# A change to a kernel

A Trainium2 kernel in Tile. Each change is traced through the code before it is run; then its result is given, and at the end why.

## The inputs

From the reference program:

~~~python
D_MODEL = 1024
BATCH = 1
SEQ = 512
DEPTH = 1
N_MEM = 256
A_HEADS = 4
A_HEAD_DIM = 64
A_V_DIM = 2 * A_HEAD_DIM
B_GROUPS = ((128, 1), (512, 4), (2048, 16))
B_HEADS_PER_GROUP = 4
B_HEAD_DIM = 128
C_HEADS = 4
C_HEAD_DIM = 128
N_BRANCHES = 3
BRANCH_WIDTH = 512
D_FF = -(-8 * D_MODEL // (3 * 256)) * 256
Q_BLOCK = 128
EPS = 1e-6
ALIBI_MAX_BIAS = 8.0
A_QK_COLS = A_HEADS * 2 * A_HEAD_DIM
A_V_COLS = A_HEADS * A_V_DIM
B_COLS = len(B_GROUPS) * B_HEADS_PER_GROUP * B_HEAD_DIM
C_Q_COLS = C_HEADS * C_HEAD_DIM
IN_SIZES = (A_QK_COLS, A_QK_COLS, A_V_COLS, B_COLS, B_COLS, B_COLS, C_Q_COLS)
D_IN = sum(IN_SIZES)
DEPTH_2 = 2
CHUNK = 64
D_MIX = D_MODEL
D_A = D_MIX // 2
D_B = D_MIX - D_A
HGRN_KDIM = 128
HGRN_HEADS = D_A // HGRN_KDIM
HGRN_VDIM = D_A // HGRN_HEADS
POOL_WINDOWS = (2, 4, 8, 16)
POOL_GROUPS = len(POOL_WINDOWS)
POOL_CH = D_B // POOL_GROUPS
D_IN_2 = 4 * D_A + D_B
D_FF_2 = ((8 * D_MODEL // 3) + 127) // 128 * 128
XA_HEADS = 4
def setup_inputs(seed=0):
    out = dict(first_inputs(seed))
    for name, value in second_inputs(seed + 1).items():
        if name != "x":
            out[name + "_2"] = value
    return out
def setup_inputs(seed=0):
    import zlib
    import numpy as np
    out = dict(_drawn_inputs(seed))
    spreads = {}
    factors = {'b_gate': 8.0,
     'a_q_norm': 4.396,
     'a_k_norm': 4.758,
     'a_lambda_k1': 8.0,
     'a_lambda_q2': 8.0,
     'a_subln': 4.902,
     'b_q_norm': 8.0,
     'b_k_norm': 8.0,
     'mem_norm': 8.0,
     'c_q_norm': 8.0,
     'c_k_norm': 8.0,
     'norm_ffn': 2.847,
     'xa_norm_2': 5.387,
     'mem_norm_2': 3.686,
     'ffn2_norm_2': 4.833}
    for name, (base, spread) in spreads.items():
        noise = np.random.default_rng([zlib.crc32(name.encode()), seed]).standard_normal(out[name].shape)
        drawn = base * np.exp(spread * noise) if base else spread * noise
        out[name] = __import__('jax').numpy.asarray(drawn.astype(out[name].dtype))
    for name, factor in factors.items():
        out[name] = (out[name] * factor).astype(out[name].dtype)
    return out
~~~

## The kernel

This version passes the check below. Parts that the changes do not touch are left out, as marked.

~~~python
from contextlib import ExitStack
import numpy as np
import concourse.bass as bass
import concourse.tile as tile
from concourse import mybir
F32 = mybir.dt.float32
F32R = mybir.dt.float32r
U32 = mybir.dt.uint32
I32 = mybir.dt.int32
U8 = mybir.dt.uint8
AF = mybir.ActivationFunctionType
ALU = mybir.AluOpType
AX = mybir.AxisListType
T, D, F, M = 512, 1024, 2816, 256
FT = F // 128
EPS = 1e-6
NEG = -1.0e30
FGROUPS = ((0, 8), (8, 8), (16, 6))
POOLW = (2, 4, 8, 16)
COLS = [
    ("norm_mix", 8), ("mem_norm", 8), ("norm_ffn", 8), ("b_gate", 24),
    ("a_q_norm", 1), ("a_k_norm", 1), ("a_subln", 1), ("b_q_norm", 1), ("b_k_norm", 1),
# ... lines 23 to 27 left out
COL = {}
NCOL = 0
# ... lines 30 to 32 left out
def wstat(w):
    k, m = w.shape
    return np.ascontiguousarray(
        w.reshape(k // 128, 128, m // 128, 128).transpose(2, 1, 0, 3)
    ).reshape(m // 128, 128, k)
def wmov(w):
    k, m = w.shape
    return np.ascontiguousarray(w.reshape(k // 128, 128, m).transpose(1, 0, 2)).reshape(128, -1)
# ... lines 41 to 85 left out
def constants():
# ... lines 87 to 111 left out
    return {
        "bias_a": ba, "bias_b": bb, "masks": mk.reshape(128, 448), "cinv": ci,
        "ident": np.eye(128, dtype=np.float32),
    }
class Job:
    def __init__(self, gen):
        self.gen, self.done, self.res = gen, False, None
    def step(self):
        try:
            return next(self.gen)
        except StopIteration as e:
            self.done, self.res = True, e.value
            return 0.0
class Jobs:
    def __init__(self):
        self.queue, self.late = [], []
    def add(self, gen):
        j = Job(gen)
        self.queue.append(j)
        return j
    def defer(self, after, gen):
        j = Job(gen)
        self.late.append([after, j])
        return j
    def step(self):
        if self.late and (self.late[0][0] <= 0 or not self.queue):
            j = self.late.pop(0)[1]
            while not j.done:
                j.step()
            return 0.0
        if not self.queue:
            return None
        j = self.queue[0]
        t = j.step()
        if j.done:
            self.queue.pop(0)
        for l in self.late:
            l[0] -= t
        return t
    def pump(self, us):
        while us > 0:
            t = self.step()
            if t is None:
                return
            us -= t
    def need(self, *jobs):
        for j in jobs:
            while not j.done:
                self.step()
    def weave(self, gen, scale=1.0):
        while True:
            try:
                gap = next(gen)
            except StopIteration as e:
                return e.value
            self.pump(gap * scale)
class Builder:
    def __init__(self, ctx, tc, t, out, dbg=None, plan=None):
        self.tc, self.nc, self.t, self.out, self.dbg = tc, tc.nc, t, out, dbg or {}
        p = lambda name, bufs, **k: ctx.enter_context(tc.tile_pool(name=name, bufs=bufs, **k))
        PS = bass.MemoryType.PSUM
        self.const = p("const", 1)
        self.wpool = p("wpool", 3)
        self.s4 = p("s4", S4)
        self.wk = p("wk", 2)
        self.st = p("st", 4)
        self.jobs = Jobs()
        self.plan, self.used, self.fetched = plan, [], []
        self.keep = p("dram", 1, space=bass.MemoryType.DRAM).tile([2, 8, 128, 512], F32, name="keep")
        self.pmm = p("pmm", 4, space=PS)
        self.po = p("po", 1, space=PS)
        self.ps = p("ps", 3, space=PS)
    def pair(self, name):
        return self.s4.tile([128, 2, 512], F32R, tag="s4", name=name)
    def f4(self, name, shape=(128, 1024)):
        return self.s4.tile(list(shape), F32, tag="s4", name=name)
    def r4(self, name, shape=(128, 1024)):
        return self.s4.tile(list(shape), F32R, tag="s4", name=name)
    def zt(self, name):
        return self.wk.tile([128, 1024], F32, tag="z", name=name, bufs=NZ)
    def ptile(self, name, shape):
        return self.wk.tile(list(shape), F32R, tag="pt", name=name, bufs=NPT)
    def f2(self, name, n=512):
        return self.wk.tile([128, 528], F32, tag="f2", name=name, bufs=NF2)[:, :n]
    def stat(self, name, n=16):
        return self.st.tile([128, n], F32, tag="stat", name=name, bufs=16)
    def astat(self, name):
        return self.st.tile([128, 16], F32, tag="astat", name=name, bufs=8)
    def bank(self, name, n=512):
        return self.pmm.tile([128, n], F32, tag="mm", name=name)
    def sbank(self, name, n=512):
        return self.ps.tile([128, n], F32, tag="ps", name=name)
    def col(self, name, i=0):
        c = COL[name] + i
        return self.cols[:, c:c + 1]
    def split(self, hi, lo, src, scale=None):
        nc = self.nc
        if scale is None:
            nc.scalar.copy(hi, src)
            nc.vector.tensor_tensor(lo, src, hi.bitcast(F32), op=ALU.subtract)
        else:
            nc.scalar.activation(hi, src, AF.Copy, scale=scale)
            nc.vector.scalar_tensor_tensor(lo, src, scale, hi.bitcast(F32), op0=ALU.mult, op1=ALU.subtract)
    def mm3(self, out, ah, al, bh, bl, start, stop):
        mm = self.nc.tensor.matmul
        mm(out, ah, bh, start=start, stop=False)
        mm(out, ah, bl, start=False, stop=False)
        mm(out, al, bh, start=False, stop=stop)
    def wload(self, name, *idx, cols=None):
        key = (name, idx, cols)
        self.used.append(key)
        if self.plan is None:
            return self.wfetch(key)
        n = len(self.used)
        assert self.plan[n - 1] == key
        while len(self.fetched) < min(n + AHEAD, len(self.plan)):
            self.fetched.append(self.wfetch(self.plan[len(self.fetched)]))
        return self.fetched[n - 1]
    def wfetch(self, key):
# ... lines 231 to 237 left out
        raw = self.wpool.tile([128, 1024], F32, tag="wraw", name="wraw", bufs=WRAW)
        hi = self.wpool.tile([128, 1024], F32R, tag="whi", name="whi", bufs=WHL)
        lo = self.wpool.tile([128, 1024], F32R, tag="wlo", name="wlo", bufs=WHL)
# ... lines 241 to 243 left out
    def rsqrt(self, y, v, n):
        nc = self.nc
        h = self.stat("rs_h")[:, :n]
        t = self.stat("rs_t")[:, :n]
        nc.vector.tensor_scalar(h, v, -0.5, None, op0=ALU.mult)
        nc.vector.tensor_scalar(y.bitcast(U32), v.bitcast(U32), 1, None, op0=ALU.logical_shift_right)
        nc.vector.tensor_scalar(y.bitcast(I32), y.bitcast(I32), -1, 0x5F3759DF, op0=ALU.mult, op1=ALU.add)
        for _ in range(3):
            nc.vector.tensor_tensor(t, y, y, op=ALU.mult)
            nc.vector.tensor_tensor(t, t, h, op=ALU.mult)
            nc.vector.scalar_tensor_tensor(y, t, 1.5, y, op0=ALU.add, op1=ALU.mult)
    def colsum_rsqrt(self, sq, nt, ones):
        nc = self.nc
        ps = self.sbank("ms")
        for b in range(nt):
            nc.tensor.matmul(ps[:, b:b + 1], sq[:, b * 128:(b + 1) * 128], ones, start=True, stop=True)
        v = self.stat("ms_v")[:, :nt]
        nc.vector.tensor_scalar(v, ps[:, :nt], EPS, None, op0=ALU.add)
        r = self.st.tile([128, 4], F32, tag="rt", name="rt", bufs=6)
        self.rsqrt(r[:, :nt], v, nt)
        return r
    def bcast(self, r, nt):
        nc = self.nc
        ps = self.sbank("bc")
        for b in range(nt):
            nc.tensor.matmul(ps[:, b * 128:(b + 1) * 128], r[:, b:b + 1].to_broadcast([128, 128]), self.ident,
                             start=True, stop=True)
        o = self.wk.tile([128, 512], F32, tag="rb", name="rb", bufs=2)
        nc.scalar.copy(o[:, :nt * 128], ps[:, :nt * 128])
        return o
    def sumsq(self, xs, n, add=None):
        nc = self.nc
        add = add or nc.gpsimd
        acc = self.f2("acc", n)
        for k in range(8):
            if k == 0:
                nc.scalar.activation(acc, xs[k], AF.Square)
            else:
                s = self.f2("sq")[:, :n]
                nc.scalar.activation(s, xs[k], AF.Square)
                add.tensor_tensor(acc, acc, s, op=ALU.add)
        return acc
    def gained(self, xs, norm, off, n=512):
# ... lines 287 to 292 left out
        else:
            for k in range(0, 8, 2):
                h = self.s4.tile([128, 2, 2, n], F32R, tag="s4", name=f"m{k}")
# ... lines 296 to 299 left out
    def prep(self, xs, norm, off=0):
        h = self.gained(xs, norm, off)
        r = self.colsum_rsqrt(self.sumsq(xs, 512), 4, self.onesD)
        return h, r, self.bcast(r, 4)
    def gemm_fm(self, out, w, hs, order=None, base=0, start=True, stop=True):
        order = order or range(len(hs))
        wh, wl = w
        for n, k in enumerate(order):
            s = slice((base + k) * 128, (base + k + 1) * 128)
            self.mm3(out, wh[:, s], wl[:, s], hs[k][0], hs[k][1],
                     start=start and n == 0, stop=stop and n == len(order) - 1)
    def gemm_tm(self, outs, wsrc, n, hs):
        mm = self.nc.tensor.matmul
        step = 2
# ... lines 314 to 324 left out
    def load_x(self):
        xs = self.xtiles("x")
        for k in range(8):
            self.nc.sync.dma_start(out=xs[k], in_=self.t["x"][k])
        return xs
    def xtiles(self, name):
        ts = [self.f4(name, (128, 2, 512)) for _ in range(4)]
        return [ts[k // 2][:, k % 2] for k in range(8)]
    def dump(self, name, aps):
        if name in self.dbg:
            for n, ap in enumerate(aps):
                self.nc.sync.dma_start(out=self.dbg[name][n], in_=ap)
    def setup(self):
        nc, t = self.nc, self.t
        c = self.const
        self.ident = c.tile([128, 128], F32, name="ident")
        self.cols = c.tile([128, NCOL], F32, name="cols")
        nc.scalar.dma_start(out=self.cols, in_=t["cols"])
        nc.scalar.dma_start(out=self.ident, in_=t["ident"])
        self.cinv = c.tile([128, 64], F32, name="cinv")
        self.masks = c.tile([128, 576], U8, name="masks")
        self.ones = c.tile([128, 128], F32, name="ones")
        nc.vector.memset(self.ones, 1.0)
        self.onesD = c.tile([128, 1], F32, name="onesD")
        nc.vector.memset(self.onesD, 1.0 / D)
        self.ones128 = c.tile([128, 1], F32, name="ones128")
        nc.vector.memset(self.ones128, 1.0 / 128)
        self.one = self.ones[:, 0:1]
        d = c.tile([128, 48], F32, name="derived")
        self.gqa, self.gsub, self.gqb, self.gqc, self.nlam = (d[:, n:n + 1] for n in range(5))
# ... lines 355 to 358 left out
        self.bgh = c.tile([128, 24], F32, name="bgh")
        b = COL["b_gate"]
        nc.vector.tensor_scalar(self.bgh, self.cols[:, b:b + 24], 0.5, None, op0=ALU.mult)
        self.hnh = c.tile([128, 8], F32, name="hnh")
# ... lines 363 to 365 left out
    def setup_lam(self):
        nc, d = self.nc, self.d
        l = COL["a_lambda_q1"]
        pr = d[:64, 8:10]
        nc.vector.tensor_tensor(pr[:, 0:1], self.cols[:64, l:l + 1], self.cols[:64, l + 1:l + 2], op=ALU.mult)
        nc.vector.tensor_tensor(pr[:, 1:2], self.cols[:64, l + 2:l + 3], self.cols[:64, l + 3:l + 4], op=ALU.mult)
        ps = self.sbank("lam")
        nc.tensor.matmul(ps[:, :2], self.ones[:64], pr, start=True, stop=True)
        nc.scalar.activation(d[:, 10:12], ps[:, :2], AF.Exp)
        nc.vector.tensor_scalar(self.nlam, d[:, 10:11], d[:, 11:12], 0.2, op0=ALU.subtract, op1=ALU.add)
        nc.vector.tensor_scalar(self.nlam, self.nlam, -1.0, None, op0=ALU.mult)
    def setup_lb(self):
# ... lines 378 to 383 left out
        c = self.const.tile([128, 12, 4], F32, name="lbt")
        l = COL["lb_logits_2"]
        a0, a1 = self.cols[:, l:l + 4], self.cols[:, l + 4:l + 8]
        mx, e0, e1, s, r, lb, om, ln1, ln2, g, df, w = (c[:, n] for n in range(12))
# ... lines 388 to 400 left out
        for src, dst in ((lb, ln1), (om, ln2)):
# ... lines 402 to 406 left out
        self.om, self.lnlb, self.lnom, self.lndf = om, ln1, ln2, df
# ... lines 408 to 428 left out
    def headnorm(self, R, nseg, w):
        nc = self.nc
        sq = self.f4("sqr")
        n = nseg * w
        nc.gpsimd.tensor_tensor(sq[:, :n], R, R, op=ALU.mult)
        v = self.stat("hn_v")[:, :nseg]
        nc.vector.tensor_reduce(v, sq[:, :n].rearrange("p (a b) -> p a b", a=nseg), axis=AX.X, op=ALU.add)
        nc.vector.tensor_scalar(v, v, 1.0 / w, EPS, op0=ALU.mult, op1=ALU.add)
        f = self.stat("hn_f")[:, :nseg]
        self.rsqrt(f, v, nseg)
        r3 = R.rearrange("p (a b) -> p a b", a=nseg)
        nc.vector.tensor_tensor(r3, r3, f[:, :, None].to_broadcast([128, nseg, w]), op=ALU.mult)
    def unit(self, u, h, r, gq, gk, seg):
        nc = self.nc
        b = [self.bank("pu", 384) for _ in range(4)]
        yield from self.gemm_tm(b, ("units", u), 384, h)
        R = self.f4("R", (128, 4, 256))
        v = self.pair("v")
        for tt in range(4):
            ts = slice(tt * 128, tt * 128 + 128)
            nc.scalar.activation(R[:, tt], b[tt][:, :256], AF.Copy, scale=r[:, tt:tt + 1])
            self.split(v[:, 0, ts], v[:, 1, ts], b[tt][:, 256:], r[:, tt:tt + 1])
        self.headnorm(R.rearrange("p a b -> p (a b)"), 1024 // seg, seg)
        def late():
            out = []
            for e, g in ((0, gq), (1, gk)):
                ps = self.sbank("tr")
                for tt in range(4):
                    nc.tensor.transpose(ps[:, tt * 128:(tt + 1) * 128], R[:, tt, e * 128:(e + 1) * 128], self.ident)
                qk = self.pair("qk")
                self.split(qk[:, 0], qk[:, 1], ps, g)
                out.append(qk)
            yield 0.5
            return out
        j = self.jobs.defer(9.0, late())
        return j, v
    def unit_res(self, job):
        self.jobs.need(job)
        late, v = job.res
        self.jobs.need(late)
        return late.res[0], late.res[1], v
    def unit_rms_fm(self, po, dst, gcol, extra=None):
        nc = self.nc
        sq = self.f2("osq")
        nc.scalar.activation(sq, po, AF.Square)
        yield 1.0
        r = self.colsum_rsqrt(sq, 4, self.ones128)
        yield 2.0
        rb = self.bcast(r, 4)
        o = self.f2("on")
        nc.vector.scalar_tensor_tensor(o, po, gcol, rb, op0=ALU.mult, op1=ALU.mult)
        if extra is not None:
            nc.gpsimd.tensor_tensor(o, o, extra, op=ALU.mult)
        self.split(dst[:, 0], dst[:, 1], o)
    def staged(self, n, *stages):
        for t in range(n + len(stages) - 1):
            for i in range(len(stages) - 1, -1, -1):
                if 0 <= t - i < n:
                    yield stages[i](t - i)
    def attn_a(self, hd, u):
        nc = self.nc
        q, k, v = u
        bias = self.f4("bias")
        nc.sync.dma_start(out=bias[:, :896], in_=self.t["bias_a"][hd])
        po = self.po.tile([128, 512], F32, tag="po", name="po")
        zs, pts = {}, {}
        def scores(r):
# ... lines 496 to 498 left out
            for c in range(2):
                cp = slice(c * 64, c * 64 + 64)
                s = self.sbank("s")
                self.mm3(s, q[cp, 0, qs], q[cp, 1, qs], k[cp, 0], k[cp, 1], True, True)
                nc.vector.tensor_tensor_reduce(
                    out=z[:, c * 512:(c + 1) * 512], in0=s, in1=bias[:, (3 - r) * 128:(3 - r) * 128 + 512],
                    scale=1.0, scalar=-3.0e38, op0=ALU.add, op1=ALU.max, accum_out=m[:, c:c + 1])
            nc.vector.tensor_scalar(m[:, 2:4], m[:, 0:2], -1.0, None, op0=ALU.mult)
            for c in range(2):
# ... lines 508 to 514 left out
        def turn(r):
            z = zs.pop(r)
            if r % 2 == 0:
                pts[r // 2] = self.ptile("pt", (128, 2, 4, 256))
            pt, c = pts[r // 2], slice(r % 2 * 128, r % 2 * 128 + 128)
            tr = self.sbank("tr")
            for kt in range(4):
                ks = slice(kt * 128, kt * 128 + 128)
                nc.tensor.transpose(tr[:, ks], z[:, ks], self.ident)
            self.split(pt[:, 0, :, c], pt[:, 1, :, c], tr.rearrange("p (a b) -> p a b", a=4))
            return 1.0
        def pv(r):
            if r % 2 == 0:
                return 0.0
            qs = slice((r - 1) * 128, (r + 1) * 128)
            pt = pts.pop(r // 2)
            for kt in range(4):
                ks = slice(kt * 128, kt * 128 + 128)
                self.mm3(po[:, qs], v[:, 0, ks], v[:, 1, ks], pt[:, 0, kt], pt[:, 1, kt], kt == 0, kt == 3)
            return 1.0
        yield from self.staged(4, scores, turn, pv)
        o = self.pair("oa")
        yield from self.unit_rms_fm(po, o, self.gsub)
        return o[:, 0], o[:, 1]
    def attn_b(self, j, us):
        nc = self.nc
        bias = self.f4("bias")
        nc.sync.dma_start(out=bias[:, :896], in_=self.t["bias_b"][j, :, :896])
        bias2 = self.f2("bias2", 256)
        nc.sync.dma_start(out=bias2, in_=self.t["bias_b"][j, :, 896:])
        po = self.po.tile([128, 512], F32, tag="po", name="po")
        (q1, k1, v1), (q2, k2, v2), (q3, k3, v3) = us
        zs, pts, p2s = {}, {}, {}
        def scores(r):
            qs = slice(r * 128, r * 128 + 128)
            z = zs[r] = self.zt("z")
            m = self.astat("m")
            s1, s2 = self.sbank("s1"), self.sbank("s2", 256)
            self.mm3(s1, q1[:, 0, qs], q1[:, 1, qs], k1[:, 0], k1[:, 1], True, True)
            self.mm3(s2[:, :128], q2[:, 0, qs], q2[:, 1, qs], k2[:, 0, qs], k2[:, 1, qs], True, True)
            self.mm3(s2[:, 128:], q3[:, 0, qs], q3[:, 1, qs], k3[:, 0, qs], k3[:, 1, qs], True, True)
            nc.vector.tensor_tensor_reduce(
                out=z[:, :512], in0=s1, in1=bias[:, (3 - r) * 128:(3 - r) * 128 + 512],
                scale=1.0, scalar=-3.0e38, op0=ALU.add, op1=ALU.max, accum_out=m[:, 0:1])
            nc.vector.tensor_tensor_reduce(
                out=z[:, 512:768], in0=s2, in1=bias2,
                scale=1.0, scalar=-3.0e38, op0=ALU.add, op1=ALU.max, accum_out=m[:, 1:2])
            nc.vector.tensor_scalar(m[:, 2:3], m[:, 0:1], m[:, 1:2], -1.0, op0=ALU.max, op1=ALU.mult)
            nc.scalar.activation(z[:, :768], z[:, :768], AF.Exp, bias=m[:, 2:3], accum_out=m[:, 3:4])
# ... lines 564 to 566 left out
        def turn(r):
            z = zs.pop(r)
            if r % 2 == 0:
                pts[r // 2] = self.ptile("pt", (128, 2, 4, 256))
            pt, c = pts[r // 2], slice(r % 2 * 128, r % 2 * 128 + 128)
            p2 = p2s[r] = self.wk.tile([128, 2, 256], F32R, tag="pt2", name="pt2", bufs=3)
# ... lines 573 to 579 left out
        def pv(r):
# ... lines 581 to 588 left out
            for rr in (r - 1, r):
                p2 = p2s.pop(rr)
                qs = slice(rr * 128, rr * 128 + 128)
                for e, v in ((0, v2), (1, v3)):
                    c = slice(e * 128, e * 128 + 128)
                    self.mm3(po[:, qs], v[:, 0, qs], v[:, 1, qs], p2[:, 0, c], p2[:, 1, c], False, rr == r and e == 1)
            return 1.0
        yield from self.staged(4, scores, turn, pv)
        o = self.pair("ob")
        self.split(o[:, 0], o[:, 1], po)
        return o[:, 0], o[:, 1]
    def attn_mem(self, score, pvs, sc=None):
        nc = self.nc
        z = self.zt("z")
        m = self.astat("m")
        z3 = z.rearrange("p (a b) -> p a b", a=4)
        for qp in range(2):
            s = self.sbank("s")
            for e in range(2):
                score(s[:, e * 256:(e + 1) * 256], 2 * qp + e)
            q2 = slice(2 * qp, 2 * qp + 2)
            nc.vector.tensor_reduce(m[:, q2], s.rearrange("p (a b) -> p a b", a=2), axis=AX.X, op=ALU.max)
            if sc is None:
                nc.vector.tensor_scalar(m[:, 4 + 2 * qp:6 + 2 * qp], m[:, q2], -1.0, None, op0=ALU.mult)
            else:
                nc.vector.scalar_tensor_tensor(m[:, 4 + 2 * qp:6 + 2 * qp], m[:, q2], -1.0, sc[:, q2],
                                               op0=ALU.mult, op1=ALU.mult)
            for e in range(2):
                qt = 2 * qp + e
                nc.scalar.activation(z[:, qt * 256:(qt + 1) * 256], s[:, e * 256:(e + 1) * 256], AF.Exp,
                                     bias=m[:, 4 + qt:5 + qt], scale=1.0 if sc is None else sc[:, qt:qt + 1],
                                     accum_out=m[:, 8 + qt:9 + qt])
            nc.vector.reciprocal(m[:, 12 + 2 * qp:14 + 2 * qp], m[:, 8 + 2 * qp:10 + 2 * qp])
            for qt in (2 * qp, 2 * qp + 1):
                nc.vector.tensor_scalar(z3[:, qt], z3[:, qt], m[:, 12 + qt:13 + qt], None, op0=ALU.mult)
            yield 1.0
        yield 1.0
        pt = self.ptile("pt", (128, 2, 2, 512))
        for mt in range(2):
            tr = self.sbank("tr")
            for qt in range(4):
                nc.tensor.transpose(tr[:, qt * 128:(qt + 1) * 128], z3[:, qt, mt * 128:(mt + 1) * 128], self.ident)
            self.split(pt[:, 0, mt], pt[:, 1, mt], tr)
            yield 1.0
        outs = []
        for vt in pvs:
            po = self.po.tile([128, 512], F32, tag="po", name="po")
            for mt in range(2):
                self.mm3(po, vt[mt][0], vt[mt][1], pt[:, 0, mt], pt[:, 1, mt], mt == 0, mt == 1)
            o = self.pair("om")
            self.split(o[:, 0], o[:, 1], po)
            outs.append((o[:, 0], o[:, 1]))
            yield 1.0
        return outs
    def load_mem(self, src):
        ms = []
        for k in range(0, 8, 4):
            m = self.f4("mem", (128, 4, 256))
            for e in range(4):
                self.nc.sync.dma_start(out=m[:, e], in_=src[k + e])
                ms.append(m[:, e])
        return ms
    def gate_pre(self, g, d, h, rb, th):
        pg = self.bank("pg")
        wg = self.wload("wgate", g * 8 + d)
        self.gemm_fm(pg, wg, h, order=range(4), stop=False)
        yield 2.6
        self.gemm_fm(pg, wg, h, order=range(4, 8), start=False)
        tg = self.f2("tg")
        self.nc.vector.tensor_tensor(tg, pg, rb, op=ALU.mult)
        self.nc.scalar.activation(th, tg, AF.Tanh, bias=self.bgh[:, g * 8 + d:g * 8 + d + 1], scale=0.5)
        yield 2.6
    def gate(self, g, d, o, h, rb, acc, first, th=None):
        nc = self.nc
        if th is None:
            th = self.f2("th")
            yield from self.gate_pre(g, d, h, rb, th)
        pb = self.bank("pb")
        self.gemm_fm(pb, self.wload("wbranch", g, d), o)
        a = acc[d // 2][:, d % 2]
        if first:
            nc.vector.scalar_tensor_tensor(a, th, 1.0, pb, op0=ALU.add, op1=ALU.mult)
        else:
            tb = self.f2("tb")
            nc.vector.scalar_tensor_tensor(tb, th, 1.0, pb, op0=ALU.add, op1=ALU.mult)
            nc.gpsimd.tensor_tensor(a, a, tb, op=ALU.add)
        yield 2.6
    def block1(self):
        nc, t, J = self.nc, self.t, self.jobs
# ... lines 678 to 684 left out
        K = self.f4("K", (128, 2, 512))
# ... lines 686 to 698 left out
        for hp in range(2):
# ... lines 700 to 705 left out
            self.split(kp[:, 0], kp[:, 1], ps, self.col("c_k_norm"))
            ck.append(kp)
        r = self.colsum_rsqrt(self.sumsq(xs, 512), 4, self.onesD)
        rb = self.bcast(r, 4)
# ... lines 710 to 713 left out
        for e in range(2):
            R = self.f4("Rq", (128, 2, 512))
            for n in range(2):
                tt = 2 * e + n
                nc.scalar.activation(R[:, n], b[tt], AF.Copy, scale=r[:, tt:tt + 1])
            self.headnorm(R.rearrange("p a b -> p (a b)"), 8, 128)
            Rs.append(R)
        gk = self.col("a_k_norm")
        ua = [J.add(self.unit(n, h, r, self.gqa, gk, 64)) for n in range(2)]
        self.setup_lam()
        J.pump(10.0)
        def attn_c(i):
            ps = self.sbank("tr")
            for tt in range(4):
                nc.tensor.transpose(ps[:, tt * 128:(tt + 1) * 128], Rs[tt // 2][:, tt % 2, i * 128:(i + 1) * 128], self.ident)
            cq = self.pair("cq")
            self.split(cq[:, 0], cq[:, 1], ps, self.gqc)
            kp, ko = ck[i // 2], (i % 2) * 256
            yield 1.0
            def score(out, qt):
                qs = slice(qt * 128, qt * 128 + 128)
                self.mm3(out, cq[:, 0, qs], cq[:, 1, qs], kp[:, 0, ko:ko + 256], kp[:, 1, ko:ko + 256], True, True)
            vs = slice(i * 128, i * 128 + 128)
            return (yield from self.attn_mem(score, [[(v[:, 0, vs], v[:, 1, vs]) for v in cv]]))
        oc, oa, ob = [], [], []
        for i in range(4):
            oc += J.weave(attn_c(i), GC)
        acc = [self.f4("acc", (128, 2, 512)) for _ in range(4)]
        gates = lambda g, d, o, first, th=None: J.add(self.gate(g, d, o, h, rb, acc, first, th))
        ubs = {}
        unit_b = lambda n: J.add(self.unit(4 + n, h, r, self.gqb, self.col("b_k_norm"), 128))
        for n in range(4):
            u = self.unit_res(ua[n])
            gates(2, 2 * n, oc, True)
            if n < 2:
                ua.append(J.add(self.unit(n + 2, h, r, self.gqa, gk, 64)))
            else:
                ubs[n - 2] = unit_b(n - 2)
            gates(2, 2 * n + 1, oc, True)
            oa.append(J.weave(self.attn_a(n, u), GA))
        ubs[2] = unit_b(2)
        ths, ga, pre = [], iter(range(8)), iter(range(8))
        def th_next():
            d = next(pre)
            if d % 2 == 0:
                self.tp = self.f4("th", (128, 2, 512))
            ths.append(self.tp[:, d % 2])
            J.add(self.gate_pre(1, d, h, rb, ths[d]))
        for j in range(4):
            for _ in range((3, 2, 3, 0)[j]):
                gates(0, next(ga), oa, False)
            if j == 3:
                th_next()
                th_next()
            us = [self.unit_res(ubs[3 * j + g]) for g in range(3)]
            if j < 3:
                for g in range(3):
                    ubs[3 * j + 3 + g] = unit_b(3 * j + 3 + g)
            else:
                for _ in range(4):
                    th_next()
            ob.append(J.weave(self.attn_b(j, us), GB))
        self.dump("oa", [a[0].bitcast(F32) for a in oa])
        self.dump("ob", [a[0].bitcast(F32) for a in ob])
        self.dump("oc", [a[0].bitcast(F32) for a in oc])
        ah = []
        for d in range(8):
            J.need(gates(1, d, ob, False, ths[d] if d < len(ths) else None))
            p = self.pair("ah")
            self.split(p[:, 0], p[:, 1], acc[d // 2][:, d % 2])
            ah.append((p[:, 0], p[:, 1]))
        xn = self.xtiles("xn")
        for d in range(8):
            xo = self.f2("xo")
            nc.sync.dma_start(out=xo, in_=t["x"][d])
            p = self.bank("po")
            self.gemm_fm(p, self.wload("wout", d), ah)
            v = lambda a: a.rearrange("p (r s) -> p r s", r=4)
# ... lines 792 to 794 left out
    def mix(self, xs, l):
# ... lines 796 to 800 left out
        Q = [self.f4("Q") for _ in range(2)]
        Z = [self.f4("Z") for _ in range(2)]
        P = [None, None]
        for dst, m0 in ((Z, 4), (Q, 0)):
# ... lines 805 to 808 left out
        L = [self.f4("L") for _ in range(2)]
        K = [self.f4("K") for _ in range(2)]
# ... lines 811 to 818 left out
        P = Z
# ... lines 820 to 834 left out
        J = self.jobs
        V, G, ob = [None] * 4, [None] * 2, [None] * 4
        def values():
            b = [self.bank("pi") for _ in range(4)]
            yield from self.gemm_tm(b, ("wmixi", l), 512, h)
            for n in range(4):
                v = V[n] = self.pair("v")
                self.split(v[:, 0], v[:, 1], b[n], r[:, n:n + 1])
        def gate(m):
            if m % 2 == 0:
                G[m // 2] = self.f4("G")
            p = self.bank("pg")
            wg = self.wload("wmix", l, 8 + m)
            self.gemm_fm(p, wg, h, order=range(4), stop=False)
            yield 2.6
            self.gemm_fm(p, wg, h, order=range(4, 8), start=False)
            tg, th = self.f2("tg"), self.f2("th")
            tt(tg, p, rb, op=ALU.mult)
            act(th, tg, AF.Tanh, scale=0.5)
            stt(G[m // 2][:, (m % 2) * 512:(m % 2 + 1) * 512], th, 1.0, tg, op0=ALU.add, op1=ALU.mult)
            yield 2.6
# ... lines 856 to 859 left out
        def pool(j):
# ... lines 861 to 869 left out
            tt(u[:, 16:], p, rb, op=ALU.mult)
            cur, step = u, 1
            for n in range(j + 1):
                nx = pads[1 + n % 2]
                lo = 2 * step - 1
                nc.gpsimd.tensor_tensor(nx[:, lo:], cur[:, lo:], cur[:, lo - step:528 - step], op=ALU.add)
                cur, step = nx, 2 * step
            y = self.f2("y")
            stt(y, cur[:, 16:], 1.0 / win, u[:, 16:], op0=ALU.mult, op1=ALU.subtract)
            tt(cur[:, 16:32], cur[:, 16:32], self.cinv[:, j * 16:(j + 1) * 16], op=ALU.mult)
            tt(y[:, :16], cur[:, 16:32], u[:, 16:32], op=ALU.subtract)
            yp = self.pair("yp")
            self.split(yp[:, 0], yp[:, 1], y)
            yield 2.6
            def late():
                p = self.bank("pp")
                ws = slice(j * 128, j * 128 + 128)
                self.mm3(p, wp[:, 0, ws], wp[:, 1, ws], yp[:, 0], yp[:, 1], True, True)
                o = self.pair("ob")
                self.split(o[:, 0], o[:, 1], p, self.col("pool_scale_2", l * 4 + j))
                ob[j] = (o[:, 0], o[:, 1])
                yield 0.7
            return J.defer(8.0, late())
        jv = J.add(values())
        jg = [J.add(gate(m)) for m in range(4)]
        jp = [J.add(pool(j)) for j in range(3)]
        jm = J.add(self.mem_prep(l))
        jp.append(J.add(pool(3)))
        jkv = J.add(self.mem_kv(l, jm))
        oa = []
        for e in range(2):
            oa += J.weave(self.hgrn(e, Q[e], K[e], P[e], V, G, l, jv, jg), GH)
        J.need(jv, *jg, *jp)
        J.need(*[j.res for j in jp])
        J.need(jkv)
        self.dump(f"oa_{l}", [a[0].bitcast(F32) for a in oa])
        self.dump(f"ob_{l}", [a[0].bitcast(F32) for a in ob])
        return oa + ob, jkv.res
    def mix_out(self, o, l):
        nc = self.nc
        xs = self.xtiles("x")
        for d in range(8):
            xo = self.f2("xo")
            nc.sync.dma_start(out=xo, in_=self.keep[l, d])
            p = self.bank("pd")
            self.gemm_fm(p, self.wload("wout2", l, d), o, order=(4, 5, 6, 7, 0, 1, 2, 3))
            nc.vector.tensor_tensor(xs[d], p, xo, op=ALU.add)
        return xs
    def hgrn(self, e, q, k, P, V, Gs, l, jv, jg):
        nc = self.nc
        act, tt = nc.scalar.activation, nc.vector.tensor_tensor
        S = self.f4("S")
        nc.gpsimd.memset(S, 0.0)
        AT = self.zt("AT").rearrange("p (a b) -> p a b", a=8)
# ... lines 924 to 928 left out
        qh, ql = (self.wk.tile([128, 1024], F32R, tag="z", name=n, bufs=NZ) for n in ("qh", "ql"))
        self.split(qh, ql, q)
        for c in range(2):
            ps = self.sbank("dg")
            for b in range(4):
                s = slice((c * 4 + b) * 128, (c * 4 + b + 1) * 128)
# ... lines 935 to 938 left out
        def halves(a, hs):
            v = a.rearrange("p (g c) -> p g c", c=2 * hs)
            return v[:, :, :hs], v[:, :, hs:]
        X = []
        for n in range(9):
# ... lines 944 to 965 left out
            if n < 7:
                for b in range(8):
                    s, c = slice(b * 128, b * 128 + 128), slice(b * 64, b * 64 + 64)
                    self.mm3(ps[:, c], kk[0][:, s], kk[1][:, s], qc[:, 0, c], qc[:, 1, c], True, True)
                at = AT.rearrange("p a (g c) -> p a g c", c=2 * hs)[:, :, :, hs:]
                mk = self.masks[:, None, n * 64:(n + 1) * 64].to_broadcast([128, 8, 64])
                nc.vector.copy_predicated(at, mk.rearrange("p a (g c) -> p a g c", c=hs),
                                          ps.rearrange("p (a g c) -> p a g c", a=8, c=hs))
            elif n == 7:
                for b in range(4):
                    s = slice(b * 128, b * 128 + 128)
                    self.mm3(ps[:, s], kc[:, 0, s], kc[:, 1, s], qc[:, 0, s], qc[:, 1, s], True, True)
                x = self.pair("x1")
                self.split(x[:, 0], x[:, 1], ps)
                X.append(x)
            else:
                for c in range(2):
                    if c:
                        ps = self.sbank("lv")
                    for b in range(2):
                        s, ts = slice(c * 256 + b * 128, c * 256 + b * 128 + 128), slice(c * 256, c * 256 + 256)
                        self.mm3(ps[:, b * 256:(b + 1) * 256], kc[:, 0, s], kc[:, 1, s], qc[:, 0, ts], qc[:, 1, ts],
                                 True, True)
                    x = self.pair("x2")
                    self.split(x[:, 0], x[:, 1], ps)
                    X.append(x)
            if n < 8:
                G_ = 1024 // (2 * hs)
                nc.gpsimd.tensor_tensor(Sl, Sl, Pr[:, :, hs - 1:hs].to_broadcast([128, G_, hs]), op=ALU.add)
                tt(Pr, Pr, Pl[:, :, hs - 1:hs].to_broadcast([128, G_, hs]), op=ALU.add)
            yield 1.0
        ah, al = self.r4("ah", (128, 8, 128)), self.r4("al", (128, 8, 128))
        self.split(ah, al, AT)
        self.jobs.need(jv)
        yield 1.0
        outs = []
        for c in range(2):
            po = self.po.tile([128, 512], F32, tag="po", name="po")
            vs = slice((2 * e + c) * 128, (2 * e + c + 1) * 128)
            for b in range(4):
                bs = slice(b * 128, b * 128 + 128)
                x1 = slice((2 * c + b // 2) * 128, (2 * c + b // 2 + 1) * 128)
                src = [(b, ah[:, 4 * c + b], al[:, 4 * c + b])]
                if b % 2:
                    src.append((b - 1, X[0][:, 0, x1], X[0][:, 1, x1]))
                if b >= 2:
                    for n in range(2):
                        x2 = slice(n * 256 + (b - 2) * 128, n * 256 + (b - 1) * 128)
                        src.append((n, X[1 + c][:, 0, x2], X[1 + c][:, 1, x2]))
                for n, (sb, hi, lo) in enumerate(src):
                    self.mm3(po[:, bs], V[sb][:, 0, vs], V[sb][:, 1, vs], hi, lo, n == 0, n == len(src) - 1)
            o = self.pair("oh")
            n = l * 4 + 2 * e + c
            self.jobs.need(jg[2 * e + c])
            yield from self.unit_rms_fm(po, o, self.hnh[:, n:n + 1], Gs[e][:, c * 512:(c + 1) * 512])
            outs.append((o[:, 0], o[:, 1]))
        return outs
    def mem_stats(self):
        nc = self.nc
        mem = self.load_mem(self.t["mem2"])
        r = self.colsum_rsqrt(self.sumsq(mem, M), 2, self.onesD)
        self.rm2 = self.const.tile([128, 2], F32, name="rm2")
        nc.vector.tensor_copy(self.rm2, r[:, :2])
        self.rmb2 = self.const.tile([128, 256], F32, name="rmb2")
        nc.vector.tensor_copy(self.rmb2, self.bcast(r, 2)[:, :256])
    def mem_prep(self, l):
        mem = self.load_mem(self.t["mem2"])
        yield 0.0
        return self.gained(mem, "mem_norm_2", l * 8, M)
    def mem_kv(self, l, jm):
        nc, t = self.nc, self.t
        mg = jm.res
        ks = []
        for m in range(8):
            if m % 2 == 0:
                kp = self.pair("xk")
            p = self.bank("pk", 256)
            wk = self.wload("xwk", l, m)
            self.gemm_fm(p, wk, mg, order=range(4), stop=False)
            yield 1.3
            self.gemm_fm(p, wk, mg, order=range(4, 8), start=False)
            tk = self.f2("tk", 256)
            nc.vector.tensor_tensor(tk, p, self.rmb2, op=ALU.mult)
            c = slice((m % 2) * 256, (m % 2) * 256 + 256)
            self.split(kp[:, 0, c], kp[:, 1, c], tk)
            ks.append((kp[:, 0, c], kp[:, 1, c]))
            yield 1.3
        vs = [[None, None], [None, None]]
# ... lines 1054 to 1061 left out
    def xattn(self, xs, kv, l):
# ... lines 1063 to 1066 left out
        sc = self.st.tile([128, 4], F32, tag="sc", name="sc", bufs=2)
        nc.vector.tensor_scalar(sc, r, 1.0 / 16, None, op0=ALU.mult)
        J = self.jobs
        def query(m):
            p = self.bank("pq")
            wq = self.wload("xwq", l, m)
            self.gemm_fm(p, wq, h, order=range(4), stop=False)
            yield 2.6
            self.gemm_fm(p, wq, h, order=range(4, 8), start=False)
            q = self.pair("xq")
            self.split(q[:, 0], q[:, 1], p)
            yield 2.6
            return q
        jq = [J.add(query(m)) for m in range(8)]
        J.pump(15.0)
        os = []
        for i in range(4):
            J.need(*jq[2 * i:2 * i + 2])
            qs = [j.res for j in jq[2 * i:2 * i + 2]]
            def score(out, qt, qs=qs, i=i):
                s = slice(qt * 128, qt * 128 + 128)
                for c in range(2):
                    self.mm3(out, qs[c][:, 0, s], qs[c][:, 1, s], ks[2 * i + c][0], ks[2 * i + c][1], c == 0, c == 1)
            pvs = []
            for c in range(2):
                o = slice((i % 2) * 256 + c * 128, (i % 2) * 256 + c * 128 + 128)
                pvs.append([(vs[mt][i // 2][:, 0, o], vs[mt][i // 2][:, 1, o]) for mt in range(2)])
            os += J.weave(self.attn_mem(score, pvs, sc), GX)
        for d in range(8):
            p = self.bank("pd")
            self.gemm_fm(p, self.wload("xwo", l, d), os)
            nc.vector.tensor_tensor(xs[d], p, xs[d], op=ALU.add)
    def final(self, xs):
        nc = self.nc
        r = self.colsum_rsqrt(self.sumsq(xs, 512), 4, self.onesD)
        rb = self.bcast(r, 4)
        for k in range(8):
            y = self.f2("y")
            nc.vector.scalar_tensor_tensor(y, xs[k], self.col("final_norm_2", k), rb, op0=ALU.mult, op1=ALU.mult)
            nc.sync.dma_start(out=self.out[k], in_=y)
# ... lines 1107 to 1127 left out
            self.xattn(xs, kv, l)
            self.dump(f"xa_{l}", xs)
            self.ffn(xs, 2 + 2 * l, "ffn2_norm_2", l * 8, 0.5)
            self.dump(f"f2_{l}", xs)
        self.final(xs)
S4 = 28
NZ = 3
NPT = 2
NF2 = 7
WRAW = 3
WHL = 3
AHEAD = 3
TL = True
GA, GB, GC, GH, GX = 2.2, 2.5, 0.9, 3.2, 1.5
class Planned(Exception):
    pass
def build(nc, arrays, phases="all", dbg=()):
    import concourse.bacc as bacc
    def trace(nc, plan):
        t = {}
        for n, a in arrays.items():
            t[n] = nc.dram_tensor(f"in_{n}_dram", a.shape, mybir.dt.from_np(a.dtype), kind="ExternalInput").ap()
        out = nc.dram_tensor("out_0_dram", (8, 128, T), F32, kind="ExternalOutput").ap()
        dt = {n: nc.dram_tensor(f"dbg_{n}", (k, 128, T), F32, kind="ExternalOutput").ap() for n, k in dbg}
        with tile.TileContext(nc, schedule_with_timeline_sim=TL) as tc, ExitStack() as ctx:
            b = Builder(ctx, tc, t, out, dt, plan)
            b.run(phases)
            if plan is None:
                raise Planned(b.used)
    try:
        trace(bacc.Bacc("TRN2", target_bir_lowering=False, num_devices=1), None)
    except Planned as e:
        plan = e.args[0]
    trace(nc, plan)
def kernel(**inputs):
    import concourse.bacc as bacc
    from concourse.bass_utils import run_bass_kernel_spmd
    arrays = layout({k: np.asarray(v) for k, v in inputs.items()})
    nc = bacc.Bacc("TRN2", target_bir_lowering=False, num_devices=1)
    build(nc, arrays)
    res = run_bass_kernel_spmd(nc, [{f"in_{n}_dram": a for n, a in arrays.items()}], core_ids=[0])
    o = res.results[0]["out_0_dram"]
    return np.ascontiguousarray(o.reshape(D, T).T).reshape(1, T, D)
~~~

## The check

Each version is built for the chip and then run in the instruction-level simulator with its race detector on. The run must end, and the outputs must be finite and agree with the reference within bounds. A version can fail by a data race, a semaphore race, a deadlock, NaN or inf, wrong values, a read of memory that it has not written, or a refusal by the build. The simulator fills memory that was never written with NaN and refuses most reads of bytes that still belong to an earlier tile. Tile gives a tile its slot at its first write; tiles of one tag take their slots in the order in which the code first writes them, while other ready work may be reordered; a deadlock over slots is found when the kernel is built.

## Change 1, to the kernel above

~~~diff
--- before.py
+++ after.py
@@ -124,7 +124,7 @@
             return 0.0
 class Jobs:
     def __init__(self):
-        self.queue, self.late = [], []
+        self.queue, self.late, self.tails = [], [], []
     def add(self, gen):
         j = Job(gen)
         self.queue.append(j)
@@ -158,12 +158,26 @@
         for j in jobs:
             while not j.done:
                 self.step()
+    def tail(self, gen):
+        j = Job(gen)
+        self.tails.append(j)
+        return j
+    def step_tails(self):
+        for j in list(self.tails):
+            j.step()
+            if j.done:
+                self.tails.remove(j)
+    def finish(self, scale=1.0):
+        while self.tails:
+            self.step_tails()
+            self.pump(scale)
     def weave(self, gen, scale=1.0):
         while True:
             try:
                 gap = next(gen)
             except StopIteration as e:
                 return e.value
+            self.step_tails()
             self.pump(gap * scale)
 class Builder:
     def __init__(self, ctx, tc, t, out, dbg=None, plan=None):
@@ -178,9 +192,9 @@
         self.jobs = Jobs()
         self.plan, self.used, self.fetched = plan, [], []
         self.keep = p("dram", 1, space=bass.MemoryType.DRAM).tile([2, 8, 128, 512], F32, name="keep")
-        self.pmm = p("pmm", 4, space=PS)
-        self.po = p("po", 1, space=PS)
-        self.ps = p("ps", 3, space=PS)
+        self.pmm = p("pmm", NMM, space=PS)
+        self.po = p("po", NPO, space=PS)
+        self.ps = p("ps", NPS, space=PS)
     def pair(self, name):
         return self.s4.tile([128, 2, 512], F32R, tag="s4", name=name)
     def f4(self, name, shape=(128, 1024)):
@@ -467,19 +481,21 @@
         late, v = job.res
         self.jobs.need(late)
         return late.res[0], late.res[1], v
-    def unit_rms_fm(self, po, dst, gcol, extra=None):
+    def unit_rms_fm(self, po, name, gcol, extra=None):
         nc = self.nc
         sq = self.f2("osq")
         nc.scalar.activation(sq, po, AF.Square)
         yield 1.0
         r = self.colsum_rsqrt(sq, 4, self.ones128)
-        yield 2.0
+        yield 1.0
         rb = self.bcast(r, 4)
         o = self.f2("on")
         nc.vector.scalar_tensor_tensor(o, po, gcol, rb, op0=ALU.mult, op1=ALU.mult)
         if extra is not None:
             nc.gpsimd.tensor_tensor(o, o, extra, op=ALU.mult)
+        dst = self.pair(name)
         self.split(dst[:, 0], dst[:, 1], o)
+        return dst[:, 0], dst[:, 1]
     def staged(self, n, *stages):
         for t in range(n + len(stages) - 1):
             for i in range(len(stages) - 1, -1, -1):
@@ -533,9 +549,7 @@
                 self.mm3(po[:, qs], v[:, 0, ks], v[:, 1, ks], pt[:, 0, kt], pt[:, 1, kt], kt == 0, kt == 3)
             return 1.0
         yield from self.staged(4, scores, turn, pv)
-        o = self.pair("oa")
-        yield from self.unit_rms_fm(po, o, self.gsub)
-        return o[:, 0], o[:, 1]
+        return self.jobs.tail(self.unit_rms_fm(po, "oa", self.gsub))
     def attn_b(self, j, us):
         nc = self.nc
         bias = self.f4("bias")
@@ -622,24 +636,24 @@
             for qt in (2 * qp, 2 * qp + 1):
                 nc.vector.tensor_scalar(z3[:, qt], z3[:, qt], m[:, 12 + qt:13 + qt], None, op0=ALU.mult)
             yield 1.0
-        yield 1.0
-        pt = self.ptile("pt", (128, 2, 2, 512))
-        for mt in range(2):
-            tr = self.sbank("tr")
-            for qt in range(4):
-                nc.tensor.transpose(tr[:, qt * 128:(qt + 1) * 128], z3[:, qt, mt * 128:(mt + 1) * 128], self.ident)
-            self.split(pt[:, 0, mt], pt[:, 1, mt], tr)
+        def tail():
+            pt = self.ptile("pt", (128, 2, 2, 512))
+            for mt in range(2):
+                tr = self.sbank("tr")
+                for qt in range(4):
+                    nc.tensor.transpose(tr[:, qt * 128:(qt + 1) * 128], z3[:, qt, mt * 128:(mt + 1) * 128], self.ident)
+                self.split(pt[:, 0, mt], pt[:, 1, mt], tr)
             yield 1.0
-        outs = []
-        for vt in pvs:
-            po = self.po.tile([128, 512], F32, tag="po", name="po")
-            for mt in range(2):
-                self.mm3(po, vt[mt][0], vt[mt][1], pt[:, 0, mt], pt[:, 1, mt], mt == 0, mt == 1)
-            o = self.pair("om")
-            self.split(o[:, 0], o[:, 1], po)
-            outs.append((o[:, 0], o[:, 1]))
-            yield 1.0
-        return outs
+            outs = []
+            for vt in pvs:
+                po = self.po.tile([128, 512], F32, tag="po", name="po")
+                for mt in range(2):
+                    self.mm3(po, vt[mt][0], vt[mt][1], pt[:, 0, mt], pt[:, 1, mt], mt == 0, mt == 1)
+                o = self.pair("om")
+                self.split(o[:, 0], o[:, 1], po)
+                outs.append((o[:, 0], o[:, 1]))
+            return outs
+        return self.jobs.tail(tail())
     def load_mem(self, src):
         ms = []
         for k in range(0, 8, 4):
@@ -736,14 +750,16 @@
             vs = slice(i * 128, i * 128 + 128)
             return (yield from self.attn_mem(score, [[(v[:, 0, vs], v[:, 1, vs]) for v in cv]]))
         oc, oa, ob = [], [], []
-        for i in range(4):
-            oc += J.weave(attn_c(i), GC)
+        jc = [J.weave(attn_c(i), GC) for i in range(4)]
         acc = [self.f4("acc", (128, 2, 512)) for _ in range(4)]
         gates = lambda g, d, o, first, th=None: J.add(self.gate(g, d, o, h, rb, acc, first, th))
         ubs = {}
         unit_b = lambda n: J.add(self.unit(4 + n, h, r, self.gqb, self.col("b_k_norm"), 128))
         for n in range(4):
             u = self.unit_res(ua[n])
+            if n == 0:
+                J.finish(GC)
+                oc = [j.res[0] for j in jc]
             gates(2, 2 * n, oc, True)
             if n < 2:
                 ua.append(J.add(self.unit(n + 2, h, r, self.gqa, gk, 64)))
@@ -760,6 +776,9 @@
             ths.append(self.tp[:, d % 2])
             J.add(self.gate_pre(1, d, h, rb, ths[d]))
         for j in range(4):
+            if j == 0:
+                J.finish(GA)
+                oa = [a.res for a in oa]
             for _ in range((3, 2, 3, 0)[j]):
                 gates(0, next(ga), oa, False)
             if j == 3:
@@ -899,6 +918,8 @@
         oa = []
         for e in range(2):
             oa += J.weave(self.hgrn(e, Q[e], K[e], P[e], V, G, l, jv, jg), GH)
+        J.finish(GH)
+        oa = [j.res for j in oa]
         J.need(jv, *jg, *jp)
         J.need(*[j.res for j in jp])
         J.need(jkv)
@@ -996,10 +1017,8 @@
             yield 1.0
         ah, al = self.r4("ah", (128, 8, 128)), self.r4("al", (128, 8, 128))
         self.split(ah, al, AT)
-        self.jobs.need(jv)
-        yield 1.0
-        outs = []
-        for c in range(2):
+        def tail(c):
+            self.jobs.need(jv)
             po = self.po.tile([128, 512], F32, tag="po", name="po")
             vs = slice((2 * e + c) * 128, (2 * e + c + 1) * 128)
             for b in range(4):
@@ -1014,12 +1033,10 @@
                         src.append((n, X[1 + c][:, 0, x2], X[1 + c][:, 1, x2]))
                 for n, (sb, hi, lo) in enumerate(src):
                     self.mm3(po[:, bs], V[sb][:, 0, vs], V[sb][:, 1, vs], hi, lo, n == 0, n == len(src) - 1)
-            o = self.pair("oh")
             n = l * 4 + 2 * e + c
             self.jobs.need(jg[2 * e + c])
-            yield from self.unit_rms_fm(po, o, self.hnh[:, n:n + 1], Gs[e][:, c * 512:(c + 1) * 512])
-            outs.append((o[:, 0], o[:, 1]))
-        return outs
+            return (yield from self.unit_rms_fm(po, "oh", self.hnh[:, n:n + 1], Gs[e][:, c * 512:(c + 1) * 512]))
+        return [self.jobs.tail(tail(c)) for c in range(2)]
     def mem_stats(self):
         nc = self.nc
         mem = self.load_mem(self.t["mem2"])
@@ -1091,7 +1108,9 @@
             for c in range(2):
                 o = slice((i % 2) * 256 + c * 128, (i % 2) * 256 + c * 128 + 128)
                 pvs.append([(vs[mt][i // 2][:, 0, o], vs[mt][i // 2][:, 1, o]) for mt in range(2)])
-            os += J.weave(self.attn_mem(score, pvs, sc), GX)
+            os.append(J.weave(self.attn_mem(score, pvs, sc), GX))
+        J.finish()
+        os = [o for j in os for o in j.res]
         for d in range(8):
             p = self.bank("pd")
             self.gemm_fm(p, self.wload("xwo", l, d), os)
@@ -1137,7 +1156,8 @@
 WRAW = 3
 WHL = 3
 AHEAD = 3
-TL = True
+NMM, NPS, NPO = 4, 3, 1
+TL = False
 GA, GB, GC, GH, GX = 2.2, 2.5, 0.9, 3.2, 1.5
 class Planned(Exception):
     pass
~~~

### Trace

1. The diff, hunk by hunk.
 - `Jobs` gains `tails`, `tail`, `step_tails` and `finish`; `weave` steps every tail once per yield, before pumping.
 - The PSUM pools take `NMM`, `NPS`, `NPO` = 4, 3, 1; tags mm, po and ps.
 - `unit_rms_fm` takes a name, yields 1.0 twice, allocates `dst` (tag s4) just before the split and returns two views.
 - `attn_a` returns a tail that reads its `po`.
 - `attn_mem`: the transposes, `pt`, `po` and `om` move into a two-step tail.
 - `block1`: `jc` holds four jobs; `finish(GC)` runs at n == 0 and `finish(GA)` at j == 0.
 - `mix`: `finish(GH)`, then `oa` becomes the results.
 - `hgrn`: each c becomes its own tail with its own `po`.
 - `xattn`: appends jobs, finishes, flattens. `TL` becomes False.

2. PSUM space. 4 + 1 + 3 = 8 tiles of at most one 2 KiB bank, the same sum as before. The Trainium skill's PSUM page gives 8 banks per partition. It fits exactly, and `po` has one slot.

3. Python level. Could a tail re-enter a running generator? `step_tails` is called from `weave` and `finish`, never from a queued job, so `need` inside a tail steps only generators that are suspended. `list(self.tails)` makes the removal safe. `return (yield from ...)` delivers the pair to `Job.res`. The attribute `tails` and method `tail` have different names. The planning trace and the second trace take identical Python paths, so the `assert self.plan[n - 1] == key` is unaffected. Closed.

4. `attn_c` trips. For i = 0 the tail is registered on return. For i = 1 the first `yield 1.0`, after `cq`, runs tail 0 step 1: `pt`, eight transposes, two splits. The qp = 0 yield runs step 2: `po`, `mm3`, `om`. Tail 0 ends before tail 1 exists. Is `z` lost with NZ = 3? `z` of i = 0 is last read in step 1, before `z` of i = 1 is written. For i = 3 the tail stays until `J.finish(GC)`, which stands before the first `gates(2, 0, oc, True)`. `unit_res(ua[0])` in between writes no z, pt or po tile in the printed lines. `j.res[0]` is the (hi, lo) pair, since `pvs` has one entry there. Closed.

5. `attn_a` trips. Head 0's tail reads its `po` in two places: `Square` in step 1 and the `scalar_tensor_tensor` in step 3. Does head 1 write `po` before step 3? `staged(4, ...)` yields scores(0), turn(0), scores(1), pv(0), turn(1), scores(2), pv(1). Tail steps follow the first three yields, so the tail is complete after scores(1). pv(0) returns without touching `po`; pv(1) is the first writer. Each step sits ahead of the new `po` in code order, so the single slot is released by work that precedes its reuse. Head 3's tail ends in `finish(GA)`, before the first `gates(0, ...)` and before `attn_b` uses `po`. Closed.

6. `xattn` trips. `attn_mem` yields twice (qp 0 and 1), just enough for the two steps of the preceding tail. `z` of trip i is first written before tail i-1 reads its own: two live against three slots. Inside the tail, c = 0 writes `po`, the split reads it, and only then c = 1 writes the next `po`. After i = 3, `J.finish()` completes the last tail and `os` flattens to eight pairs in order. Closed.

7. `hgrn` registration. `return [self.jobs.tail(tail(c)) for c in range(2)]` puts two fresh tails in the list at once. For e = 0 neither has run when `hgrn(1, ...)` starts, so the first yield of that weave calls `step_tails`, which steps both in one pass. The question is what each does up to its first yield.
 - Tail 0: `need(jv)`; `po0` is written by `mm3`; `need(jg[0])`; `sq = self.f2("osq")`, call it osq0; `activation(sq, po, AF.Square)`; then `yield 1.0`.
 - Tail 1: `need(jv)` returns at once; `po1` is written by `mm3`; `need(jg[1])`; osq1 written by `Square` of `po1`; `yield 1.0`.
 Next pass: tail 0 runs `colsum_rsqrt(osq0)`, then tail 1 does the same with osq1. Third pass: tail 0 runs `bcast`, allocates `o = self.f2("on")` as on0, and `scalar_tensor_tensor(o, po, gcol, rb, ...)` reads `po0` for the last time.

8. Slots of tag po. `po0` and `po1` share one slot because `NPO` is 1. `po1` gets its slot at its first write, which needs `po0` released, and that needs the `scalar_tensor_tensor` into on0. Could the scheduler bring tail 0's remaining work ahead of `po1`'s matmuls? Other ready work may be reordered: the column-sum matmuls of osq0 use a ps bank, and `rsqrt` and `bcast` use ps, stat, rt and rb tiles. Taken by themselves those need not wait for `po1`.

9. Slots of tag f2. `f2` always uses `tag="f2"`, so osq0, osq1 and on0 share that tag. Their first writes come in code order osq0, ..., osq1, ..., on0. Hence on0 may not be first written before osq1. osq1 is written by `Square` of `po1`, which needs `po1`'s matmuls. The cycle is: on0 after osq1; osq1 after the `po1` matmuls; `po1` after the release of `po0`; release of `po0` after on0. `NF2` = 7 does not open it, because order within the tag holds on0, not a lack of slots.

10. Would strictly emitted order avoid it instead? Then TensorE holds `po1`'s first matmul ahead of tail 0's column-sum matmul. The Trainium skill's TensorE page states that matmuls stay in program order, with only LDWEIGHTS pulled ahead. The column sum of osq0 would stand behind a matmul waiting for `po0`, whose last read needs that column sum. Same cycle, by another path.

11. Was this nesting present before? The old loop over c ran `yield from self.unit_rms_fm(...)` to its end before the next `po`, so `po0`'s last read preceded `po1`'s first write. That sequencing went away with the loop. For e = 1, `J.finish(GH)` calls `step_tails` on two fresh tails and produces the same interleave.

12. Remaining suspicion: s4 pressure. The tails of e = 0 keep `ah`, `al`, `X` and `V` alive while `hgrn(1)` writes `S`. The total of live s4 tiles rests on left-out lines of `mix` and `hgrn`, so it cannot be formed. `TL = False` selects another scheduling setting; it adds no slot and removes no dependence in the printed code.

13. Weighing. The block1 and xattn tails close, since each tail is finished before the next writer of `po`. The two `hgrn` tails interleave across a one-slot PSUM tag, and step 9's cycle exists independently of engine timing. No read of stale data arises, because the slot wait stops `po1` first. The forecast is a slot deadlock, to be found while the kernel is built.

Verdict before the run: it deadlocks (chance of passing: 4 in 100).

### Result

The version deadlocked.

~~~text
DeadlockException: Deadlock detected!
Tile po_12862 (needed by I-12863, InstMatmult from kernel.py::231) is waiting for a slot of tag 'po' (without tag= or offset=, a tile's tag is its name) of pool 'po' (bufs=1); all of that tag's slots are held by po_12829.
Tile whi_13178 (needed by I-13181, InstTensorCopy from kernel.py::224) is waiting for a slot of tag 'whi' (without tag= or offset=, a tile's tag is its name) of pool 'wpool' (bufs=3); all of that tag's slots are held by whi_12738, whi_12897, whi_13058.
Tile wraw_13368 (needed by I-13371, InstDMACopy from kernel.py::255) is waiting for a slot of tag 'wraw' (without tag= or offset=, a tile's tag is its name) of pool 'wpool' (bufs=3); all of that tag's slots are held by wraw_13177, wraw_13212, wraw_13294.
If the tiles on a line above must be live at the same time, raise bufs= for their tag or give some of them another tag.
  line 1187, in kernel: build(nc, arrays)
  line 1181, in build: trace(nc, plan)
  line 1172, in trace: with tile.TileContext(nc, schedule_with_timeline_sim=TL) as tc, ExitStack() as ctx:
~~~

## Trying a fix

Steps 7 to 9 found it: `po_12862` is the second `hgrn` tail's `po1`, waiting for the one slot that `po_12829`, `po0`, holds. A repair must finish the older tail before the younger starts; `step_tails` covers both values of e without another PSUM bank.

~~~diff
--- before.py
+++ after.py
@@ -166,6 +166,7 @@
         for j in list(self.tails):
             j.step()
-            if j.done:
-                self.tails.remove(j)
+            if not j.done:
+                break
+            self.tails.remove(j)
     def finish(self, scale=1.0):
         while self.tails:
~~~

With the break, `po0` is read for the last time before `po1` is written, and the f2 order becomes osq0, on0, osq1. The other tails run alone, so nothing changes for them. The new risk is s4 space: `ah`, `al` and three `X` tiles of e = 0 now live until the third yield of `hgrn(1)`, against 28 slots whose full count rests on left-out lines. That peak probably fits, because the later levels come after the tails. Chance of passing: 74 in 100.

The patched version passed the check.

The run confirms that finishing each tail before the next starts removes the deadlock, and that the s4 slots suffice. The patched version was not run on a chip. The patch cures the fault: it gives up only the interleave of the two `hgrn` tails, whose `po` tiles one slot cannot hold together. The overlap with later work stays. The forecast on s4 rested partly on left-out lines. Of the three `X` tiles it names, only `X[0]` and `X[2]` are read as late as the third yield; `X[1]` is read for the last time in tail 0's first step. The try's "must finish the older tail" is stricter than the fault needs: the reads of `po0` only have to be able to end without `po1`, which an early copy of `po0` out of PSUM could also allow, though that was not tried.

## Why change 1 failed

The deciding rule is the check's: tiles of one tag are first written in code order. A free f2 slot therefore does not let a later tile pass an earlier one that cannot yet be written, and a PSUM slot whose last reader also writes such a later tile is never released if the earlier tile itself waits for that slot.

Before the change, the loop over c in `hgrn` ran `yield from self.unit_rms_fm(...)` to its end, so the last read of one `po` came before the first write of the next.

On a chip. The build stops while the instructions are being ordered, so no program exists and nothing reaches a chip.

The trace in hindsight. The forecast was right. Steps 7 and 9 decided it: two fresh tails in one pass, then the order within tag f2.

Step 8 is false where it includes `bcast` in "Taken by themselves those need not wait for `po1`". Both tails' `ms` banks are emitted in pass two and tail 0's `bc` bank in pass three, all in tag ps. Thus `bc` follows tail 1's `ms`, which needs `po1`. Only tail 0's column sum and `rsqrt` come before that point, so a second cycle through ps was missed.

Step 12 rested on left-out lines. The result names no s4 wait, and the patched version passed with `TL = False` kept, so neither s4 space nor that setting was the obstacle.

To carry over. When sequential generators become tails stepped in rotation, check each shared tag whose slots can all be held at once: the last read that frees a slot must not depend on work that waits for that slot, whether directly or through the write order of another tag.
